# A change to a kernel

A Trainium2 kernel in Tile. Each change is traced through the code before it is run; then its result is given, and at the end why.

## The inputs

From the reference program:

~~~python
D_MODEL = 1024
BATCH = 1
SEQ = 128
DEPTH = 2
DEC_BATCH = 1
DEC_SEQ = 512
PAST_LEN = 128
GRID_W = 64
CHUNK = 128
Q_BLOCK = 128
A_WIDTH = D_MODEL // 2
A_GROUPS = 4
A_GC = A_WIDTH // A_GROUPS
HEAD_DIM = 64
N_Q = (D_MODEL // 2) // HEAD_DIM
N_KV = N_Q // 4
GQA = N_Q // N_KV
Q_W = N_Q * HEAD_DIM
KV_W = N_KV * HEAD_DIM
ROPE_THETA = 10000.0
C_HEAD = 64
C_WIDTH = D_MODEL // 2
C_HEADS = C_WIDTH // C_HEAD
DECAY_LORA = 64
AAA_LORA = 64
GATE_LORA = 128
N_DIR = 2
RWKV_FEAT = 3 * C_WIDTH + DECAY_LORA + AAA_LORA
GN_EPS = 64e-5
N_BRANCH = 3
D_FF = 4 * D_MODEL
ALPHA = (2 * DEPTH) ** 0.25
BETA = (8 * DEPTH) ** -0.25
IN_SIZES = (A_WIDTH, A_WIDTH, Q_W, KV_W, KV_W, 3 * C_WIDTH, N_DIR * (DECAY_LORA + AAA_LORA), GATE_LORA, N_BRANCH * D_MODEL)
IN_COLS = A_WIDTH * 2 + Q_W + 2 * KV_W + 3 * C_WIDTH + N_DIR * (DECAY_LORA + AAA_LORA) + GATE_LORA + N_BRANCH * D_MODEL
kernel_name = 'hybrid_diffusion_gmlp_gqa_rwkv7_step'
_first_inputs = setup_inputs
~~~

The reference program's inputs, by name, type and shape:

~~~text
x_prompt: float32 [1, 128, 1024]
x_sample: float32 [1, 512, 1024]
cache_k: float32 [1, 2, 128, 2, 64]
cache_v: float32 [1, 2, 128, 2, 64]
state_wkv: float32 [1, 2, 2, 8, 64, 64]
c: float32 [1, 1024]
c_ctx: float32 [1024]
w_ada: float32 [2, 1024, 6144]
b_ada: float32 [2, 6144]
w_in: float32 [2, 1024, 6784]
sgu_ln_g: float32 [2, 512]
sgu_ln_b: float32 [2, 512]
sgu_w: float32 [2, 4, 128, 128]
sgu_b: float32 [2, 4, 128]
q_norm: float32 [2, 64]
k_norm: float32 [2, 64]
rwkv_mu: float32 [2, 2, 1664]
rwkv_w0: float32 [2, 2, 512]
rwkv_w2: float32 [2, 2, 64, 512]
rwkv_a0: float32 [2, 2, 512]
rwkv_a2: float32 [2, 2, 64, 512]
rwkv_k_k: float32 [2, 512]
rwkv_k_a: float32 [2, 512]
rwkv_r_k: float32 [2, 8, 64]
rwkv_g2: float32 [2, 128, 512]
rwkv_lnx_g: float32 [2, 512]
rwkv_lnx_b: float32 [2, 512]
w_branch: float32 [2, 3, 512, 1024]
w_out: float32 [2, 1024, 1024]
ln1_g: float32 [2, 1024]
ln1_b: float32 [2, 1024]
w_up: float32 [2, 1024, 4096]
w_down: float32 [2, 4096, 1024]
ln2_g: float32 [2, 1024]
ln2_b: float32 [2, 1024]
~~~

## The kernel

This version passes the check below. Parts that the changes do not touch are left out, as marked.

~~~python
import math
from contextlib import ExitStack
from itertools import chain, islice
import numpy as np
import concourse.bass as bass
import concourse.tile as tile
from concourse import mybir
from concourse._compat import with_exitstack
F32 = mybir.dt.float32
F32R = mybir.dt.float32r
AF = mybir.ActivationFunctionType
ALU = mybir.AluOpType
AX = mybir.AxisListType
D = 1024
DEPTH = 2
NP, NS = 128, 512
NTOK = NP + NS
NT = NTOK // 128
HALF = NTOK // 2
KT = D // 128
ALPHA = (2 * DEPTH) ** 0.25
KAPPA = 0.5 * math.exp(-0.5)
NCH = NTOK // 64
NI = 2 * NCH
CG = 11
POOLT = (3,)
PRO = (1, 0, 1)
ORDER = ((0, 1), (1, 1), (0, 1), (-1, 1), (-1, 1), (0, 1), (1, 1))
GORD = (((0, 4), (4, 4), (8, 2)), ((8, 2), (4, 4), (0, 4)))
HORD = (((8, 2), (4, 4), (0, 4)), ((0, 4), (4, 4), (8, 2)))
WORD = (((8, 2), (0, 8)), ((0, 8), (8, 2)))
LASTP = (0, 1, 2)
DVEK, PREX = (5, 5), True
EARLY = 2
ADAR, FIRST = (12, 3), 5
RS, AFW = (), 512
FILL, FILLA, NG, CUT = 1, 4, 24, 256
K13 = ["e0", "e1", "e2", "e3", "e4", "w", "w", "Ld", "ec", "bon", "bon", "Y0", "Y1"]
RAWB, WB = 3, 3
class Two(list):
    cut = HALF
    def of(self, h, x):
        return x[:, self.cut:NTOK] if h else x[:, 0:self.cut]
    def at(self, h):
        return self[h][:, 0:NTOK - self.cut if h else self.cut]
class Net:
    def __init__(self, ctx, tc, a, outs, depth):
        self.tc, self.nc, self.a, self.outs, self.depth = tc, tc.nc, a, outs, depth
        P = lambda **k: ctx.enter_context(tc.tile_pool(**k))
# ... lines 50 to 52 left out
        self.w = P(name="w", bufs=2)
        self.big = P(name="big", bufs=2)
        self.kp = P(name="kp", bufs=1)
        self.sm = P(name="sm", bufs=2)
        self.dram = P(name="dram", bufs=1, space=bass.MemoryType.DRAM)
# ... lines 58 to 63 left out
    def nm(self, s):
        self.n += 1
        return f"{s}{self.n}"
    def K(self, tag, dt=F32, n=640):
        return self.kp.tile([128, n], dt, tag=tag, name=self.nm(tag), bufs=2 if tag in ("w", "bon", "f", "P", "Q") else 1,
                            padded_shape=[128, 650])
    def even16(self):
        k = [self.K(t, F32R) for t in K13]
        r = self.rav([128, 3, NTOK], F32R)
        return k[:9] + [r[:, 0], r[:, 1], r[:, 2]] + k[9:]
    def odd16(self):
        slots = [self.L([128, 6, NTOK], F32R), self.L([128, 6, NTOK], F32R), self.rav([128, 3, NTOK], F32R)]
        return [s[:, i, :] for s in slots for i in range(s.shape[1])] + [self.big1("R1", [128, NTOK], F32R)]
    def rav(self, shape, dt=F32):
        return self.big.tile(shape, dt, tag="RAV", name=self.nm("RAV"))
    def A(self, s="pa", which=None):
        if which is None:
            self.turn = which = 1 - self.turn
        return Two([self.bank(2 * which + h, s) for h in range(2)])
    def bank(self, i, s):
        return self.psA.tile([128, 512], F32, tag=f"A{i}", name=self.nm(s))
    def D(self, s="pd"):
        return self.psD.tile([128, 512], F32, tag="D", name=self.nm(s))
    def Sp(self, s="ps"):
        return self.psS.tile([128, 512], F32, tag="S", name=self.nm(s))
    def B(self, s="pb"):
        return self.psB.tile([128, 512], F32, tag="B", name=self.nm(s))
    def S(self, shape, s="s", dt=F32, bufs=None):
        return self.sm.tile(shape, dt, tag=s, name=self.nm(s), **({"bufs": bufs} if bufs else {}))
    def L(self, shape, dt=F32):
        return self.big.tile(shape, dt, tag="L", name=self.nm("L"), padded_shape=None)
    def big1(self, tag, shape, dt=F32):
        return self.big.tile(shape, dt, tag=tag, name=self.nm(tag), bufs=1)
    def load(self, out, in_):
        self.nc.sync.dma_start(out=out, in_=in_)
    def wsplit(self, src, extra=False):
        return [self.whalf(src[:, 512 * i:512 * i + 512], extra) for i in range(2)]
    def whalf(self, src, extra=False):
        nc = self.nc
        raw = self.w.tile([128, 512], F32, tag="raw", name=self.nm("raw"), bufs=RAWB)
# ... lines 104 to 108 left out
        else:
            hi = self.w.tile([128, 512], F32R, tag="hi", name=self.nm("hi"), bufs=WB)
            lo = self.w.tile([128, 512], F32R, tag="lo", name=self.nm("lo"), bufs=WB)
        self.split(raw, hi, lo)
        return hi, lo
    def mm_k(self, ps, w, k, x):
        c = slice(128 * (k % 4), 128 * (k % 4) + 128)
        for h in range(2):
            for p, (w_, x_) in enumerate(((w[0], x[0]), (w[0], x[1]), (w[1], x[0]))):
                self.nc.tensor.matmul(ps[h][:, 0:HALF], w_[:, c], x_[:, HALF * h:HALF * h + HALF],
                                      start=(k == 0 and p == 0), stop=(k == KT - 1 and p == 2))
    def mm_fm(self, ps, wb, xs, halves=(0, 1)):
        nc = self.nc
        n = len(xs)
        for h in halves:
            for k, (xh, xl) in enumerate(xs):
                hi, lo = wb[k // 4]
                c = slice(128 * (k % 4), 128 * (k % 4) + 128)
                for p, (w, x) in enumerate(((hi, xh), (hi, xl), (lo, xh))):
                    nc.tensor.matmul(ps.at(h), w[:, c], ps.of(h, x), start=(k == 0 and p == 0), stop=(k == n - 1 and p == 2))
# ... lines 129 to 150 left out
    def tm_out(self):
        a, b = self.A("tm"), self.five("tm")
        return [a[t % 2][:, 256 * (t // 2):256 * (t // 2) + 256] for t in range(4)] + [b[:, 0:256]]
    def wtm(self, src):
        return [b for kh in range(2) for b in self.wsplit(src[kh].rearrange("p k c -> p (k c)"))]
    def mm_tm(self, out, wbs, xs):
        nc = self.nc
        n = len(xs)
        for k, t in [(k, t) for k in range(n) for t in range(NT)]:
            xh, xl = xs[k]
            hi, lo = wbs[k // 2]
            c = slice(256 * (k % 2), 256 * (k % 2) + 256)
            ts = slice(128 * t, 128 * t + 128)
            alone = t == 4
            for p, (x, w) in enumerate(((xh, hi), (xh, lo), (xl, hi))):
                nc.tensor.matmul(out[t], x[:, ts], w[:, c], start=(k == 0 and p == 0 and (alone or t < 2)),
                                 stop=(k == n - 1 and p == 2 and (alone or t > 1)))
    def tm_last(self, srcs, xs, slots):
# ... lines 169 to 180 left out
        for t in range(NT):
            ts = slice(128 * t, 128 * t + 128)
            for cb in range(2):
                o = out[t][:, 256 * cb:256 * cb + 256]
                for k in range(n):
# ... lines 186 to 188 left out
                    for p, (x, w) in enumerate(((xh, hi), (xh, lo), (xl, hi))):
                        nc.tensor.matmul(o, x[:, ts], w[:, c], start=(k == 0 and p == 0), stop=(k == n - 1 and p == 2))
            yield t, out[t]
    def ev(self, ps, t):
        return [(ps.of(h, t), ps.at(h)) for h in range(2)]
    def split(self, x, hi, lo):
        self.nc.scalar.activation(hi, x, AF.Copy)
        self.nc.vector.tensor_sub(lo, x, hi.bitcast(F32))
    def consts(self):
        nc, a = self.nc, self.a
        c = self.c = {}
        cT = self.const.tile([128, KT, 2], F32, name="cT")
        self.load(cT, a["cT"])
        sg = self.const.tile([128, KT, 2], F32, name="c_sg")
# ... lines 203 to 209 left out
        c["neghalf"] = self.const.tile([128, 16], F32, name="neghalf")
        nc.gpsimd.memset(c["neghalf"], -0.5)
    def consts2(self, names):
        nc, a, c = self.nc, self.a, self.c
        for name in names:
            narrow = name in ("maskf", "maskr", "E")
            t = self.K("f") if narrow else self.const.tile(list(a[name].shape), F32, name=f"c_{name}")
            if narrow:
                n = math.prod(a[name].shape[1:])
                t = t[0:a[name].shape[0], 0:n]
                self.load(t, a[name].rearrange("p a b -> p (a b)") if name == "E" else a[name])
                c[name] = self.const.tile(list(a[name].shape), mybir.dt.bfloat16, name=f"c_{name}")
                nc.gpsimd.tensor_copy(c[name].rearrange("p a b -> p (a b)") if name == "E" else c[name], t)
            else:
                self.load(t, a[name])
                c[name] = t
        if "ident" in names:
            c["one"] = self.const.tile([128, 64], F32, name="one")
            nc.gpsimd.memset(c["one"], 1.0)
            c["neg"] = self.const.tile([128, 128], F32R, name="neg")
            nc.vector.tensor_scalar(c["neg"], c["ident"], 0.0, -1.0, ALU.mult, ALU.add)
            c["wl"] = self.const.tile([128, 2, 128], F32R, name="wl")
            for i in range(2):
                nc.gpsimd.memset(c["wl"].bitcast(F32)[64 - 64 * i:128 - 64 * i, i], 0.0)
        if "E" in names:
            c["scanf"] = self.const.tile([128, NTOK], mybir.dt.bfloat16, name="scanf")
            nc.gpsimd.memset(c["scanf"], 1.0)
            nc.gpsimd.memset(c["scanf"][:, ::64], 0.0)
    def rstd(self, out, var, eps, n, scale=1.0):
        nc = self.nc
        (nc.vector if n in RS else nc.gpsimd).tensor_scalar(out, var, scale, eps, ALU.mult, ALU.add)
        nc.gpsimd.tensor_tensor(out=out, in0=out, in1=self.c["neghalf"][:, 0:n], op=ALU.pow)
    def ada_block(self, l, cb, acc, ws, tmp=None):
        nc, a, cs = self.nc, self.a, self.c["silu"]
        for k in range(KT):
            if k:
# ... lines 246 to 259 left out
        ps = self.D("ada")
# ... lines 261 to 272 left out
    def layer_params(self, l):
# ... lines 274 to 276 left out
        def new(shape, s):
            return self.lay.tile(shape, F32, tag=s, name=self.nm(s))
# ... lines 279 to 290 left out
        for src, dst, m, b in (("w0", "w0h", 0.5, 0.0), ("a0", "a0h", 0.5, 0.0), ("k_k", "nkk", -1.0, 0.0),
                               ("k_k", "hkk", 0.5, 0.0), ("k_a", "hka", 0.5, 0.0), ("k_a", "oka", -0.5, 1.0)):
            c[dst] = new([128, c[src].shape[1]], dst)
            nc.gpsimd.tensor_scalar(c[dst], c[src], m, b, ALU.mult, ALU.add)
    def scale_bias(self, l, sh, sc, g=None, b=None):
        nc, c = self.nc, self.lc[l]
        scale, bias = self.S([128, KT, 2], "hsc", bufs=2), self.S([128, KT, 2], "hbi", bufs=2)
        nc.vector.tensor_scalar(scale, c[f"mod{sc}"], 1.0, None, ALU.add)
        if True:
            gb = lambda t: t.unsqueeze(2).to_broadcast([128, KT, 2])
            nc.vector.tensor_tensor(out=bias, in0=scale, in1=gb(b), op=ALU.mult)
            nc.vector.tensor_add(bias, bias, c[f"mod{sh}"])
            nc.vector.tensor_tensor(out=scale, in0=scale, in1=gb(g), op=ALU.mult)
        return scale, bias
    def h4(self):
        return self.hp_.tile([128, 4, NTOK], F32R, tag="h", name=self.nm("h"))
    def new_hT(self):
        g = [(self.h4(), self.h4()) for _ in range(2)]
        return g, [(g[k // 4][0][:, k % 4, :], g[k // 4][1][:, k % 4, :]) for k in range(KT)]
# ... lines 310 to 332 left out
        cs = [self.K("P"), self.K("P")]
# ... lines 334 to 387 left out
    def attn_core(self, l):
# ... lines 389 to 391 left out
        def bank():
            turn[0] ^= 1
            return self.bank(2 + turn[0], "at")
        for g in range(2):
            kk = self.big1("F6", [128, 2, 768], F32R)
            kh, kl = kk[:, 0], kk[:, 1]
            V = self.big1("V", [128, 6, 64])
# ... lines 399 to 416 left out
            for t in range(NT):
# ... lines 418 to 449 left out
                for k in range(nk):
# ... lines 451 to 456 left out
                    PT = self.K("Q")[:, 0:512] if k else den
# ... lines 458 to 465 left out
                    nc.tensor.matmul(o[64 * h:64 * h + 64, 256:512], c["one"], d4[:, h], start=True, stop=True)
# ... lines 467 to 513 left out
    def ln_stats(self, x, nch, eps):
        nc = self.nc
        st = self.S([128, 2, 6], "bn")
        n = x.shape[1] // nch
        for i in range(nch):
            nc.vector.bn_stats(st[:, i, :], x[:, n * i:n * i + n])
        mv = self.S([128, 2], "mv")
        nc.vector.bn_aggr(mv, st[:, 0:nch, :].rearrange("p a b -> p (a b)"))
        rs, nm = self.S([128, 1], "rsd"), self.S([128, 1], "nmr")
        self.rstd(rs, mv[:, 1:2], eps, 1)
        nc.vector.scalar_tensor_tensor(nm, mv[:, 0:1], -1.0, rs, ALU.mult, ALU.mult)
        return rs, nm
    def pad_evac(self, raw, ps):
        nc = self.nc
        nc.gpsimd.memset(raw[:, 0:1], 0.0)
        nc.gpsimd.memset(raw[:, 129:130], 0.0)
        nc.gpsimd.memset(raw[:, 642:643], 0.0)
        nc.scalar.activation(raw[:, 1:129], ps[0][:, 0:128], AF.Copy)
        nc.scalar.activation(raw[:, 130:2 + ps.cut], ps[0][:, 128:ps.cut], AF.Copy)
        nc.scalar.activation(raw[:, 2 + ps.cut:642], ps.at(1), AF.Copy)
    def shift(self, d, raw, mu, omu, dst):
        nc = self.nc
        for s0, n0, n1 in ((1, 0, 128), (130, 128, 640)):
            n = n1 - n0
            o = dst(n0, n1)
            nb = s0 + (1 if d else -1)
            v = (lambda ap: ap.rearrange("p (c t) -> p c t", t=64)) if len(o.shape) == 3 else (lambda ap: ap)
            nc.scalar.activation(o, v(raw[:, s0:s0 + n]), AF.Copy, scale=omu)
            nc.vector.scalar_tensor_tensor(o, v(raw[:, nb:nb + n]), mu, o, ALU.mult, ALU.add)
    def rwkv_proj(self, l, hT, tiles, pre=()):
        nc, a, c, lc = self.nc, self.a, self.c, self.lc[l]
        outs = self.fm_blocks([a["win_f"][l, i].rearrange("p k c -> p (k c)") for i in tiles], hT, tiles[0] == 0 and not pre, pre)
        for i, ps in zip(tiles, outs):
# ... lines 547 to 582 left out
    def head_pair(self, l, hp):
        nc, a, lc = self.nc, self.a, self.lc[l]
        s = {}
        s["bon"] = self.K("bon")
        s["Y"] = {}
        self.hs[hp] = s
        return s
# ... lines 590 to 623 left out
    def unit(self, l, hp, d):
# ... lines 625 to 633 left out
        raw = self.K("w", n=643)
        self.load(raw, self.rk[l][3 + 3 * hp + 0])
        self.shift(d, raw, col(mu, m(0)), col(omu, m(0)), lambda n0, n1: r[:, n0:n1])
        raw = self.K("w", n=643)
# ... lines 638 to 672 left out
        one, last = (0, 64) if d == 0 else (64, 0)
        nc.gpsimd.memset(ec[:, :, one:one + 1], 1.0)
        nc.scalar.activation(ec[:, :, own], ch(cw), AF.Exp, scale=-KAPPA)
        edge = self.S([128, NCH], "edge", bufs=2)
        nc.gpsimd.tensor_copy(edge, ec[:, :, last])
        nc.scalar.activation(cw, cw, AF.Exp, scale=KAPPA)
        yield
        RAV = self.rav([128, NCH, 3, 64])
        BK = self.big.tile([128, NCH, 2, 64], F32, tag="BK", name=self.nm("BK"), bufs=1)
        raw = self.K("w", n=643)
# ... lines 683 to 693 left out
        nc.vector.tensor_tensor(out=Kv, in0=ch(ta), in1=ch(cw), op=ALU.mult)
        nc.scalar.activation(k, k, AF.Square, scale=col(lc["k_k"], hp))
        ss = self.K("e4")[0:2, 0:640]
        s4 = ss.rearrange("h (f c t) -> h c f t", f=2, t=32)
        ps = self.B("ss")
        for h in range(2):
            nc.tensor.matmul(ps[64 * h:64 * h + 2, 0:HALF], c["blk1"][:, 129:131], k[:, HALF * h:HALF * h + HALF], start=True, stop=True)
        for h in range(2):
            nc.scalar.activation(s4[:, 5 * h:5 * h + 5], ps[64 * h:64 * h + 2, 0:HALF].rearrange("p (c f t) -> p c f t", f=2, t=32), AF.Copy)
        ssd = self.dram.tile([2, NCH, 2, 32], F32, name=self.nm("ssd"))
        self.load(ssd.rearrange("f c h t -> h (f c) t"), ss.rearrange("h (g t) -> h g t", t=32))
        nc.vector.scalar_tensor_tensor(r, r, col(lc["r_k"], hp), ta, ALU.mult, ALU.mult)
        rb = r if d else bon
        rb3 = ch(rb)
        for h in range(2):
            ps = self.B("bo")
            nc.tensor.matmul(ps[:, 0:HALF], c["blk1"][:, 0:128], r[:, HALF * h:HALF * h + HALF], start=True, stop=True)
            s0 = slice(5 * h, 5 * h + 5)
            nc.vector.tensor_tensor(out=rb3[:, s0, :], in0=ps[:, 0:HALF].rearrange("p (c t) -> p c t", t=64), in1=Vv[:, s0, :], op=ALU.mult)
        if d:
            nc.gpsimd.tensor_tensor(out=bon, in0=bon, in1=r, op=ALU.add)
        yield
        G = self.units["G", d] = self.units.get(("G", d)) or self.L([128, NCH, 6, 64])
        Ga = G[:, :, 4:6, :]
        mask = c["maskf" if d == 0 else "maskr"]
        for c0, n in GORD[d]:
            pg = [self.B("g"), self.B("g")]
            for j in range(n):
                for h in range(2):
                    pr = slice(64 * h, 64 * h + 64)
                    nc.tensor.matmul(pg[h][:, 128 * j:128 * j + 128], BK[pr, c0 + j].rearrange("p s t -> p (s t)"),
                                     RAV[pr, c0 + j, 0:2, :].rearrange("p s t -> p (s t)"), start=True, stop=True)
            for h in range(2):
                nc.vector.tensor_tensor(out=G[:, c0:c0 + n, 3:6:2, :] if h else G[:, c0:c0 + n, 1:5:3, :],
                                        in0=pg[h][:, 0:128 * n].rearrange("p (c s n) -> p c s n", s=2, n=64),
                                        in1=mask.rearrange("p (s n) -> p s n", s=2).unsqueeze(1).to_broadcast([128, n, 2, 64]), op=ALU.mult)
        for c0, n in GORD[d]:
            pk = self.B("bk")
            for j in range(n):
                nc.tensor.transpose(pk[:, 128 * j:128 * j + 128], BK[:, c0 + j].rearrange("p s t -> p (s t)"), c["ident"])
            kv = pk[:, 0:128 * n].rearrange("p (c h k) -> p c h k", c=n, h=2)
            nc.scalar.activation(G[:, c0:c0 + n, 0:4:2, :], kv, AF.Copy)
        yield
        ad = self.dram.tile([2, NI, 32, 32], F32, name=self.nm("ad"))
        for f in range(2):
            fs = slice(32 * f, 32 * f + 32)
            for h in range(2):
                self.load(ad[f].rearrange("(c h) s t -> s c h t", h=2)[:, :, h, :], Ga[fs, :, h, fs])
        NB = 2 * NI
        raw = self.big.tile([3 * NB, 1024], F32, tag="ab", name=self.nm("ab"))
        n2 = self.S([3 * NB, 32], "n2")
        for g in range(3):
            gs = slice(g * NB, g * NB + NB)
            self.load(raw[gs], ad.rearrange("f i s t -> (f i) (s t)"))
            self.load(n2[gs], ssd.rearrange("f c h t -> (f c h) t"))
        nc.vector.tensor_scalar(n2, n2, 1e-24, None, ALU.max)
        nc.vector.reciprocal(n2, n2)
        Am = raw.rearrange("p (s t) -> p s t", s=32)
        nc.vector.tensor_tensor(out=Am, in0=Am, in1=n2.unsqueeze(1).to_broadcast([3 * NB, 32, 32]), op=ALU.mult)
        nc.gpsimd.memset(raw[:, 0:1024:33], 1.0)
        T = self.S([3 * NB, CG, 32], "T", bufs=2)
        Pm = self.S([3 * NB, CG, 32], "Pm", bufs=2)
        nc.vector.tensor_tensor(out=T, in0=c["E"], in1=n2.unsqueeze(1).to_broadcast([3 * NB, CG, 32]), op=ALU.mult)
        on_pool = u % 8 in POOLT
        eng = nc.gpsimd if on_pool else nc.vector
        for q in range(31):
            i, js = (q, slice(q + 1, 32)) if d == 0 else (31 - q, slice(0, 31 - q))
            sh = [3 * NB, CG, 31 - q]
            p = Pm[:, :, 0:31 - q]
            eng.tensor_tensor(out=p, in0=T[:, :, i:i + 1].to_broadcast(sh), in1=Am[:, i, js].unsqueeze(1).to_broadcast(sh), op=ALU.mult)
            eng.tensor_tensor(out=T[:, :, js], in0=T[:, :, js], in1=p, op=ALU.add)
        Tr = self.S([3 * NB, 32, CG], "Pm", bufs=2)
        nc.vector.tensor_copy(Tr, T.rearrange("p c i -> p i c"))
        td = self.dram.tile([2, NI, 32, 32], F32, name=self.nm("td"))
        tr = self.dram.tile([NI, 32, 32], F32, name=self.nm("tr"))
        tdv = td.rearrange("f i s t -> (f i) s t")
        for g in range(3):
            w = min(CG, 32 - CG * g)
            self.load(tdv[:, CG * g:CG * g + w, :], T[g * NB:g * NB + NB, 0:w, :])
            p0 = g * NB + d * NI
            self.load(tr[:, :, CG * g:CG * g + w], Tr[p0:p0 + NI, :, 0:w])
        yield
        X = self.units["X"] = self.units.get("X") or self.big1("X", [128, NI, 128])
        X4 = X.rearrange("p (c h) n -> p c h n", h=2)
        XA = X.rearrange("p (c h) (b n) -> p c (h b) n", h=2, b=2)[:, :, ::3, :]
        for c0, n in HORD[d]:
            ps = self.B("av")
            for j in range(n):
                nc.tensor.transpose(ps[:, 128 * j:128 * j + 128], RAV[:, c0 + j, 1:3, :].rearrange("p s t -> p (s t)"), c["ident"])
            pv = ps[:, 0:128 * n].rearrange("p (c h k) -> p c h k", c=n, h=2)
            for h in range(2):
                kc, vc = slice(64 * h, 64 * h + 64), slice(64 - 64 * h, 128 - 64 * h)
                nc.scalar.activation(XA[kc, c0:c0 + n, h, :], pv[0:64, :, h], AF.Copy)
                nc.scalar.activation(X4[64:128, c0:c0 + n, h, vc], pv[64:128, :, h], AF.Copy)
        for c0, n in WORD[d]:
            ps = self.B("w")
            for j in range(n):
                for h in range(2):
                    i = 2 * (c0 + j) + h
                    vc = slice(64 - 64 * h, 128 - 64 * h)
                    nc.tensor.matmul(ps[64 * h:64 * h + 64, 64 * j:64 * j + 64], Ga[64:128, c0 + j, h, :], X[64:128, i, vc], start=True, stop=True)
            for h in range(2):
                pr = slice(64 * h, 64 * h + 64)
                nc.scalar.activation(XA[pr, c0:c0 + n, 1 - h, :], ps[pr, 0:64 * n].rearrange("p (c k) -> p c k", c=n), AF.Copy)
        nc.gpsimd.memset(Ga[64:128], 0.0)
        for h in range(2):
            for f in range(2):
                self.load(Ga[64 * h + 32 * f:64 * h + 32 * f + 32, :, h, 32 * f:32 * f + 32], td[f].rearrange("(c h) s t -> s c h t", h=2)[:, :, h, :])
        yield
        a_, b_ = (0, 32) if d == 0 else (32, 0)
        fa, fb = slice(a_, a_ + 32), slice(b_, b_ + 32)
        ra, rb_ = ([slice(64 * h + o, 64 * h + o + 32) for h in range(2)] for o in (a_, b_))
        R1 = self.big1("R1", [128, NI * 32]).rearrange("p (i t) -> p i t", t=32)
        Z = R1
        self.load(R1[fa], tr.rearrange("i t s -> t i s"))
        ps = self.B("z1")
        for c_ in range(NCH):
            for h in range(2):
                nc.tensor.matmul(ps[rb_[h], 32 * c_:32 * c_ + 32], Ga[fa, c_, h, fb], R1[fa, 2 * c_ + h, :], start=True, stop=True)
        for h in range(2):
            nc.scalar.activation(Z[rb_[h], 0:NCH, :], ps[rb_[h], 0:32 * NCH].rearrange("p (i n) -> p i n", n=32), AF.Copy)
        nc.gpsimd.memset(Ga[0:64, :, 1, :], 0.0)
        ps = self.B("z2")
        for c_ in range(NCH):
            for h in range(2):
                nc.tensor.matmul(ps[ra[h], 32 * c_:32 * c_ + 32], Z[rb_[h], c_, :], Ga[rb_[h], c_, h, fb], start=True, stop=True)
        for h in range(2):
            nc.scalar.activation(Ga[ra[h], :, h, fb], ps[ra[h], 0:32 * NCH].rearrange("p (i n) -> p i n", n=32), AF.Copy)
        for c0, n in ((0, 2), (2, 4), (6, 4)) if d == 0 else ((6, 4), (0, 2), (2, 4)):
            ps = self.B("tx")
            for j in range(n):
                nc.tensor.matmul(ps[:, 128 * j:128 * j + 128].rearrange("p (b n) -> p b n", b=2), Ga[:, c0 + j].rearrange("p h n -> p (h n)"), XA[:, c0 + j], start=True, stop=True)
            for h in range(2):
                nc.scalar.activation(X4[0:64, c0:c0 + n, h, :], ps[64 * h:64 * h + 64, 0:128 * n].rearrange("p (i n) -> p i n", n=128), AF.Copy)
            nc.gpsimd.memset(XA[64:128, c0:c0 + n], 0.0)
        for c0 in (0, 2, 4, 6, 8) if d == 0 else (8, 0, 6, 4, 2):
            ps = self.B("xp")
            for j in range(2):
                for h in range(2):
                    i = 2 * (c0 + j) + h
                    o = 256 * j + 128 * h
                    nc.tensor.matmul(ps[:, o:o + 128], X[:, i, :], G[:, c0 + j, 2 * h:2 * h + 2, :].rearrange("p s n -> p (s n)"), start=True, stop=True)
            p5 = ps.rearrange("p (c h s n) -> p c h s n", c=2, h=2, s=2)
            for h in range(2):
                kr, vr = slice(64 * h, 64 * h + 64), slice(64 - 64 * h, 128 - 64 * h)
                sc, yc = h, 1 - h
                o4 = G[:, c0:c0 + 2, 2 * h:2 * h + 2]
                nc.vector.tensor_tensor(out=o4[kr, :, sc], in0=p5[kr, :, h, 0],
                                        in1=c["ident"][kr, kr].unsqueeze(1).to_broadcast([64, 2, 64]), op=ALU.add)
                nc.vector.tensor_tensor(out=o4[kr, :, yc], in0=p5[kr, :, h, 1], in1=R[kr, c0:c0 + 2, :], op=ALU.add)
            for h in range(2):
                vr = slice(64 - 64 * h, 128 - 64 * h)
                sc, yc = h, 1 - h
                o4 = G[:, c0:c0 + 2, 2 * h:2 * h + 2]
                nc.scalar.activation(o4[vr, :, sc], p5[vr, :, h, 0], AF.Copy)
                nc.scalar.activation(o4[vr, :, yc], p5[vr, :, h, 1], AF.Copy)
        yield
        Y = pair["Y"][d] = self.K(f"Y{d}")
        St = self.S([128, 2, 2, 64], "q1k", bufs=2)
# ... lines 853 to 885 left out
    def gates(self, l, hT):
        nc, a = self.nc, self.a
        for i in range(24):
            wb = self.wsplit(a["win_f"][l, 19 + i].rearrange("p k c -> p (k c)"))
            ps = self.A("gl", 0 if i < NG else None)
            self.mm_fm(ps, wb, hT)
            t = self.K("f")
            for o, p in self.ev(ps, t):
                nc.scalar.activation(o, p, AF.Tanh, scale=0.5)
            self.load(self.gate[l][i], t)
            yield
# ... lines 897 to 917 left out
        gs = []
# ... lines 919 to 927 left out
    def merge_a(self, l):
        xa = self.branch_in(l, 0)
        for dp in range(4):
            for dt, g in enumerate(self.gated(l, 0, dp, xa)):
                self.load(self.part[l][2 * dp + dt], g)
            yield
    def merge_b(self, l):
        nc = self.nc
        xb = self.branch_in(l, 1)
        for dp in range(4):
            gb = self.gated(l, 1, dp, xb)
            for dt in range(2):
                acc = self.K("f")
                self.load(acc, self.part[l][2 * dp + dt])
                nc.gpsimd.tensor_tensor(out=acc, in0=acc, in1=gb[dt], op=ALU.add)
                self.load(self.part[l][2 * dp + dt], acc)
            yield
# ... lines 945 to 963 left out
    def res_start(self, l, which, xsrc):
        r = self.Res()
        nc, a = self.nc, self.a
        r.l, r.which = l, which
        X, BK, F6 = self.big1("X", [128, 2, 1024]), self.big1("BK", [128, 1024]), self.big1("F6", [128, 1024])
        r.y = [X[:, 0], X[:, 1], BK, F6, self.big.tile([128, 1024], F32, tag="ab", name=self.nm("y"))]
        r.st = self.S([128, NT, 4, 6], "rst", bufs=1)
        return r
    def res_rows(self, r, xsrc):
        nc, a = self.nc, self.a
        ln = "ln1" if r.which == 0 else "ln2"
        if r.which == 0:
            L = self.L([128, 7, 512])
            half = [L[:, i] for i in range(7)] + [self.big.tile([128, 512], F32, tag="ab", name=self.nm("row"))]
# ... lines 978 to 987 left out
    def res_x(self, r, t):
        for h in range(2):
            hs = slice(512 * h, 512 * h + 512)
            x = self.K(K13[8 + (2 * t + h) % 5])[:, 0:512]
            self.load(x, r.x(t)[:, hs])
            yield x, r.y[t][:, hs], h
    def res_add(self, r, t, cb, ps):
        nc = self.nc
        cs = slice(256 * cb, 256 * cb + 256)
        y = r.y[t][:, cs]
        tmp = self.S([128, 256], "q1k", bufs=2)
        nc.vector.tensor_tensor(out=tmp, in0=ps, in1=r.g[0 if t == 0 else 1][cb // 2][:, 256 * (cb % 2):256 * (cb % 2) + 256], op=ALU.mult)
        if r.which == 0:
            nc.vector.scalar_tensor_tensor(y, y, ALPHA, tmp, ALU.mult, ALU.add)
        else:
            nc.vector.tensor_add(y, y, tmp)
        nc.vector.bn_stats(r.st[:, t, cb, :], y)
# ... lines 1005 to 1009 left out
        rs, nm = self.S([128, 1], "rsd"), self.S([128, 1], "nmr")
# ... lines 1011 to 1045 left out
    def out_proj(self, l, mx, xsrc, xdst):
# ... lines 1047 to 1060 left out
        L = self.L([128, 7, 512], F32R)
# ... lines 1062 to 1064 left out
    def mlp(self, l, hT, xsrc, xdst, nxt, side):
        nc, a = self.nc, self.a
        r = self.res_start(l, 1, xsrc)
        NPC = 4
        for pc in range(NPC):
# ... lines 1070 to 1098 left out
            for cb in range(4):
                cs = slice(256 * cb, 256 * cb + 256)
                if pc == NPC - 1 and cb == 2:
                    R = self.rav([128, 3, NTOK], F32R)
# ... lines 1103 to 1126 left out
        for b, ps in enumerate(pss):
# ... lines 1128 to 1137 left out
    def ada_in(self, blocks, acc, ws):
        turn = [0]
        def w():
            turn[0] += 1
            return ws[turn[0] % len(ws)]
        for l, cb in blocks:
            yield from self.ada_block(l, cb, acc, w, lambda: self.K("w")[:, 0:512])
            yield
    def ada(self, blocks):
        for l, cb in blocks:
            acc = self.big.tile([128, 2, 512], F32, tag="ab", name=self.nm("acc"))
            yield from self.ada_block(l, cb, acc, lambda: self.K("P")[:, 0:512])
            yield
    def spread(self, main, n, side, m):
        i = 0
        for _ in main:
            i += 1
            for _ in range(m * i // n - m * (i - 1) // n):
                next(side, None)
            yield
        for _ in side:
            pass
    def steps(self, side, n):
        for _ in range(n):
            if next(side, None) == "late":
                break
    def mix(self, *gens):
        n = max(c for _, c in gens)
        for i in range(n + 1):
            for g, c in gens:
                for _ in range((i + 1) * c // n - i * c // n):
                    next(g, None)
        for g, _ in gens:
            for _ in g:
                pass
    def run(self):
        nc, a, tc = self.nc, self.a, self.tc
        self.lc = {}
        dt = lambda s, n: self.dram.tile(s, F32, name=n)
# ... lines 1177 to 1198 left out
        self.layer_params(0)
        self.consts2(("ident", "blk1"))
        mods = self.lc[0]
        weights = lambda g: [self.whalf(win(i)[:, 512 * g:512 * g + 512], g == 1 and i < 2) for i in range(3)]
# ... lines 1203 to 1205 left out
        for g in range(2):
            for _ in first:
                pass
            gs = slice(4 * g, 4 * g + 4)
            nc.vector.tensor_scalar(sc[:, gs], mods["mod1"][:, gs], 1.0, None, ALU.add)
            hi, lo = hT[0][g]
            for q in range(4):
# ... lines 1213 to 1217 left out
            if g == 0:
                xload(1)
                wt = [(b, 0, 3, self.rav([128, 3, NTOK])[:, :, 0:512]) for b in range(2)]
                X = self.big1("X", [128, 5, 512])
                wt += [(0, 3, 3, X[:, 0:3]), (1, 3, 3, self.big1("F6", [128, 3, 512])),
                       (0, 6, 2, X[:, 3:5]), (1, 6, 2, self.big1("BK", [128, 2, 512]))]
                first = self.ada_first(1, wt)
                w1 = weights(1)
                next(first)
            for k in range(4 * g, 4 * g + 4):
                for ps, w in zip(pre, w1 if g else ws):
                    self.mm_k(ps, w, k, hT[1][k])
        self.consts2(("maskf", "maskr", "E"))
        hT = hT[1]
        for l in range(dp):
            end = l == dp - 1
            self.five = self.D
            if l == 0:
                X = self.big1("X", [128, 5, 512])
# ... lines 1237 to 1244 left out
            if l == 0:
                F6 = self.big1("F6", [128, 3, 512])
                side = self.ada_in([(0, cb) for cb in range(4 + EARLY, 10)], F6[:, 0:2], [F6[:, 2], self.big1("qs", [128, 512])])
            for i, _ in enumerate(chain(self.gates(l, hT), self.merge_a(l), self.merge_b(l))):
                if i >= ADAR[0]:
                    for _ in range(ADAR[1]):
                        next(side, None)
            for _ in side:
                pass
# ... lines 1254 to 1263 left out
PP = [("mu", 26), ("w0", 8), ("a0", 8), ("k_k", 4), ("k_a", 4), ("r_k", 4), ("lnx_g", 4), ("lnx_b", 4),
      ("ln1_g", 8), ("ln1_b", 8), ("ln2_g", 8), ("ln2_b", 8)]
def pack(x):
# ... lines 1267 to 1284 left out
    o["wbr"] = c(f("w_branch").reshape(dp, 3, 4, 128, 4, 2, 128).transpose(0, 1, 4, 3, 5, 2, 6))
    o["wout"] = c(f("w_out").reshape(dp, 2, 4, 128, 4, 256).transpose(0, 4, 1, 3, 2, 5))
    o["wup"] = c(f("w_up").reshape(dp, KT, 128, 32, 128).transpose(0, 3, 2, 1, 4))
    o["wdn"] = c(f("w_down").reshape(dp, 4, 2, 4, 128, 4, 256).transpose(0, 1, 5, 2, 4, 3, 6))
    col = lambda n: f(n).reshape(dp, -1, 128)
    mu = f("rwkv_mu")
    mk = mu[:, :, 0:1536].reshape(dp, 2, 3, 4, 128).transpose(0, 1, 3, 2, 4).reshape(dp, 24, 128)
    parts = [mk, mu[:, :, 1536:], col("rwkv_w0"), col("rwkv_a0"), col("rwkv_k_k"), col("rwkv_k_a"), col("rwkv_r_k"),
             col("rwkv_lnx_g"), col("rwkv_lnx_b"), col("ln1_g"), col("ln1_b"), col("ln2_g"), col("ln2_b")]
    o["pp"] = c(np.concatenate(parts, 1).transpose(0, 2, 1))
    o["sguT"] = c(f("sgu_w").transpose(0, 3, 1, 2))
    o["wa2"] = c(np.concatenate([f("rwkv_w2"), f("rwkv_a2")], 2))
    ck = f("cache_k")[0].transpose(0, 3, 2, 1)
    o["cacheT"] = c(np.concatenate([ck, ck], 1))
    o["s0"] = c(f("state_wkv")[0].transpose(0, 1, 2, 4, 3))
    return o
def shape_constants():
    f4 = np.float32
    o = {"ident": np.eye(128, dtype=f4)}
    b = np.zeros((128, 133), f4)
    b[:64, :64] = b[64:, 64:128] = 1
    b[:, 128] = 1
# ... lines 1307 to 1309 left out
    o["blk1"] = b
    s, t = np.arange(64)[:, None], np.arange(64)[None, :]
    for n, r, a in (("maskf", s <= t, s < t), ("maskr", s >= t, s > t)):
        m = np.concatenate([r, a], 1).astype(f4)
        o[n] = np.concatenate([m, m], 0)
    e = np.zeros((3, 2 * NI, CG, 32), f4)
    for g in range(3):
        for j in range(CG):
            if CG * g + j < 32:
                e[g, :, j, CG * g + j] = 1
    o["E"] = e.reshape(6 * NI, CG, 32)
    inv = f4(10000.0) ** (-np.arange(0, 32, 2, dtype=f4) / f4(32))
    cos, sin = np.ones((NTOK, 64), f4), np.zeros((NTOK, 64), f4)
    pos = np.arange(NS)
    for x, p in enumerate((pos // 64, pos % 64)):
        ang = p.astype(f4)[:, None] * inv[None, :]
        for h in range(2):
            cs = slice(32 * x + 16 * h, 32 * x + 16 * h + 16)
            cos[NP:, cs] = np.cos(ang)
            sin[NP:, cs] = np.sin(ang) * (1 if h else -1)
    for n, v in (("cos", cos), ("sin", sin)):
        o[n] = np.ascontiguousarray(v.reshape(NT, 128, 64).transpose(1, 0, 2))
    return o
@with_exitstack
def kernel_body(ctx: ExitStack, tc: tile.TileContext, a, outs, depth=DEPTH):
    Net(ctx, tc, a, outs, depth).run()
_OUTS = [("y_prompt", (1, NP, D)), ("y_sample", (1, NS, D)), ("new_k", (1, DEPTH, NP, 2, 64)),
         ("new_v", (1, DEPTH, NP, 2, 64)), ("new_s", (1, DEPTH, 2, 8, 64, 64))]
def kernel(**inputs):
# ... lines 1339 to 1342 left out
    for name, v in {**pack(inputs), **shape_constants()}.items():
        v = np.ascontiguousarray(v)
        arrays[f"in_{name}_dram"] = v
        a[name] = nc.dram_tensor(f"in_{name}_dram", v.shape, mybir.dt.from_np(v.dtype), kind="ExternalInput").ap()
    for name, shape in _OUTS:
        outs[name] = nc.dram_tensor(f"out_{name}_dram", shape, F32, kind="ExternalOutput").ap()
    with tile.TileContext(nc, schedule_with_timeline_sim=True) as tc:
        kernel_body(tc, a, outs)
    r = _run(nc, [arrays], core_ids=[0])
    return tuple(r.results[0][f"out_{name}_dram"] for name, _ in _OUTS)
~~~

## The check

Each version is built for the chip and then run in the instruction-level simulator with its race detector on. The run must end, and the outputs must be finite and agree with the reference within bounds. A version can fail by a data race, a semaphore race, a deadlock, NaN or inf, wrong values, a read of memory that it has not written, or a refusal by the build. The simulator fills memory that was never written with NaN and refuses most reads of bytes that still belong to an earlier tile. Tile gives a tile its slot at its first write; tiles of one tag take their slots in the order in which the code first writes them, while other ready work may be reordered; a deadlock over slots is found when the kernel is built.

## Change 1, to the kernel above

~~~diff
--- before.py
+++ after.py
@@ -22,8 +22,8 @@
 KAPPA = 0.5 * math.exp(-0.5)
 NCH = NTOK // 64
 NI = 2 * NCH
-CG = 11
-POOLT = (3,)
+SB = 16
+NB = 64 // SB
 PRO = (1, 0, 1)
 ORDER = ((0, 1), (1, 1), (0, 1), (-1, 1), (-1, 1), (0, 1), (1, 1))
 GORD = (((0, 4), (4, 4), (8, 2)), ((8, 2), (4, 4), (0, 4)))
@@ -212,7 +212,7 @@
     def consts2(self, names):
         nc, a, c = self.nc, self.a, self.c
         for name in names:
-            narrow = name in ("maskf", "maskr", "E")
+            narrow = name in ("maskf", "maskr", "E", "offd")
             t = self.K("f") if narrow else self.const.tile(list(a[name].shape), F32, name=f"c_{name}")
             if narrow:
                 n = math.prod(a[name].shape[1:])
@@ -694,14 +694,14 @@
         nc.vector.tensor_tensor(out=Kv, in0=ch(ta), in1=ch(cw), op=ALU.mult)
         nc.scalar.activation(k, k, AF.Square, scale=col(lc["k_k"], hp))
         ss = self.K("e4")[0:2, 0:640]
-        s4 = ss.rearrange("h (f c t) -> h c f t", f=2, t=32)
+        s4 = ss.rearrange("h (f c t) -> h c f t", f=NB, t=SB)
         ps = self.B("ss")
         for h in range(2):
             nc.tensor.matmul(ps[64 * h:64 * h + 2, 0:HALF], c["blk1"][:, 129:131], k[:, HALF * h:HALF * h + HALF], start=True, stop=True)
         for h in range(2):
-            nc.scalar.activation(s4[:, 5 * h:5 * h + 5], ps[64 * h:64 * h + 2, 0:HALF].rearrange("p (c f t) -> p c f t", f=2, t=32), AF.Copy)
-        ssd = self.dram.tile([2, NCH, 2, 32], F32, name=self.nm("ssd"))
-        self.load(ssd.rearrange("f c h t -> h (f c) t"), ss.rearrange("h (g t) -> h g t", t=32))
+            nc.scalar.activation(s4[:, 5 * h:5 * h + 5], ps[64 * h:64 * h + 2, 0:HALF].rearrange("p (c f t) -> p c f t", f=NB, t=SB), AF.Copy)
+        ssd = self.dram.tile([NB, NCH, 2, SB], F32, name=self.nm("ssd"))
+        self.load(ssd.rearrange("f c h t -> h (f c) t"), ss.rearrange("h (g t) -> h g t", t=SB))
         nc.vector.scalar_tensor_tensor(r, r, col(lc["r_k"], hp), ta, ALU.mult, ALU.mult)
         rb = r if d else bon
         rb3 = ch(rb)
@@ -734,44 +734,32 @@
             kv = pk[:, 0:128 * n].rearrange("p (c h k) -> p c h k", c=n, h=2)
             nc.scalar.activation(G[:, c0:c0 + n, 0:4:2, :], kv, AF.Copy)
         yield
-        ad = self.dram.tile([2, NI, 32, 32], F32, name=self.nm("ad"))
-        for f in range(2):
-            fs = slice(32 * f, 32 * f + 32)
+        ad = self.dram.tile([NB, NI, SB, SB], F32, name=self.nm("ad"))
+        for f in range(NB):
+            fs = slice(SB * f, SB * f + SB)
             for h in range(2):
                 self.load(ad[f].rearrange("(c h) s t -> s c h t", h=2)[:, :, h, :], Ga[fs, :, h, fs])
-        NB = 2 * NI
-        raw = self.big.tile([3 * NB, 1024], F32, tag="ab", name=self.nm("ab"))
-        n2 = self.S([3 * NB, 32], "n2")
-        for g in range(3):
-            gs = slice(g * NB, g * NB + NB)
-            self.load(raw[gs], ad.rearrange("f i s t -> (f i) (s t)"))
-            self.load(n2[gs], ssd.rearrange("f c h t -> (f c h) t"))
+        ab = self.big.tile([NB * NI, 4, SB, SB], F32, tag="ab", name=self.nm("ab"))
+        Am, T, Pm, Tr = (ab[:, i] for i in range(4))
+        n2 = self.S([NB * NI, SB], "n2")
+        self.load(Am.rearrange("p s t -> p (s t)"), ad.rearrange("f i s t -> (f i) (s t)"))
+        self.load(n2, ssd.rearrange("f c h t -> (f c h) t"))
         nc.vector.tensor_scalar(n2, n2, 1e-24, None, ALU.max)
         nc.vector.reciprocal(n2, n2)
-        Am = raw.rearrange("p (s t) -> p s t", s=32)
-        nc.vector.tensor_tensor(out=Am, in0=Am, in1=n2.unsqueeze(1).to_broadcast([3 * NB, 32, 32]), op=ALU.mult)
-        nc.gpsimd.memset(raw[:, 0:1024:33], 1.0)
-        T = self.S([3 * NB, CG, 32], "T", bufs=2)
-        Pm = self.S([3 * NB, CG, 32], "Pm", bufs=2)
-        nc.vector.tensor_tensor(out=T, in0=c["E"], in1=n2.unsqueeze(1).to_broadcast([3 * NB, CG, 32]), op=ALU.mult)
-        on_pool = u % 8 in POOLT
-        eng = nc.gpsimd if on_pool else nc.vector
-        for q in range(31):
-            i, js = (q, slice(q + 1, 32)) if d == 0 else (31 - q, slice(0, 31 - q))
-            sh = [3 * NB, CG, 31 - q]
-            p = Pm[:, :, 0:31 - q]
-            eng.tensor_tensor(out=p, in0=T[:, :, i:i + 1].to_broadcast(sh), in1=Am[:, i, js].unsqueeze(1).to_broadcast(sh), op=ALU.mult)
-            eng.tensor_tensor(out=T[:, :, js], in0=T[:, :, js], in1=p, op=ALU.add)
-        Tr = self.S([3 * NB, 32, CG], "Pm", bufs=2)
+        sh = [NB * NI, SB, SB]
+        nc.vector.tensor_tensor(out=Am, in0=Am, in1=n2.unsqueeze(1).to_broadcast(sh), op=ALU.mult)
+        nc.vector.tensor_tensor(out=T, in0=c["E"], in1=n2.unsqueeze(1).to_broadcast(sh), op=ALU.mult)
+        for q in range(SB - 1):
+            i, js, cs = (q, slice(q + 1, SB), slice(0, q + 1)) if d == 0 else (SB - 1 - q, slice(0, SB - 1 - q), slice(SB - 1 - q, SB))
+            sh = [NB * NI, q + 1, SB - 1 - q]
+            p = Pm[:, cs, 0:SB - 1 - q]
+            nc.vector.tensor_tensor(out=p, in0=T[:, cs, i:i + 1].to_broadcast(sh), in1=Am[:, i, js].unsqueeze(1).to_broadcast(sh), op=ALU.mult)
+            nc.vector.tensor_tensor(out=T[:, cs, js], in0=T[:, cs, js], in1=p, op=ALU.add)
         nc.vector.tensor_copy(Tr, T.rearrange("p c i -> p i c"))
-        td = self.dram.tile([2, NI, 32, 32], F32, name=self.nm("td"))
-        tr = self.dram.tile([NI, 32, 32], F32, name=self.nm("tr"))
-        tdv = td.rearrange("f i s t -> (f i) s t")
-        for g in range(3):
-            w = min(CG, 32 - CG * g)
-            self.load(tdv[:, CG * g:CG * g + w, :], T[g * NB:g * NB + NB, 0:w, :])
-            p0 = g * NB + d * NI
-            self.load(tr[:, :, CG * g:CG * g + w], Tr[p0:p0 + NI, :, 0:w])
+        td = self.dram.tile([NB, NI, SB, SB], F32, name=self.nm("td"))
+        tr = self.dram.tile([NB, NI, SB, SB], F32, name=self.nm("tr"))
+        for o, t in ((tr, Tr), (td, T)):
+            self.load(o.rearrange("f i s t -> (f i) s t"), t)
         yield
         X = self.units["X"] = self.units.get("X") or self.big1("X", [128, NI, 128])
         X4 = X.rearrange("p (c h) n -> p c h n", h=2)
@@ -795,30 +783,46 @@
             for h in range(2):
                 pr = slice(64 * h, 64 * h + 64)
                 nc.scalar.activation(XA[pr, c0:c0 + n, 1 - h, :], ps[pr, 0:64 * n].rearrange("p (c k) -> p c k", c=n), AF.Copy)
-        nc.gpsimd.memset(Ga[64:128], 0.0)
+        R1 = self.big1("R1", [128, NCH * 64])
+        D, E = R1.rearrange("p (i t) -> p i t", t=SB * 2), R1.rearrange("p (c t) -> p c t", t=64)
+        W = self.S([128, NCH, 64], "tW", bufs=1)
+        nc.gpsimd.memset(D[0:64], 0.0)
+        nc.gpsimd.memset(W, 0.0)
+        for f in range(NB):
+            fs, gs = slice(SB * f, SB * f + SB), slice(SB * (f % 2), SB * (f % 2) + SB)
+            self.load(D[fs, :, gs], tr[f].rearrange("i t s -> t i s"))
+        for f in range(NB):
+            fs = slice(SB * f, SB * f + SB)
+            for h in range(2):
+                self.load(W[64 * h + SB * f:64 * h + SB * f + SB, :, fs], td[f].rearrange("(c h) s t -> s c h t", h=2)[:, :, h, :])
+        yield
+        Z = self.S([128, NCH, 64], "tZ", bufs=1)
+        halves = ((0, 8), (8, 2))
+        for f in range(2):
+            fs = slice(32 * f, 32 * f + 32)
+            ps = self.B("z1")
+            for j in range(NCH):
+                for h in range(2):
+                    nc.tensor.matmul(ps[64 * h:64 * h + 64, 32 * j:32 * j + 32], Ga[fs, j, h, :], D[fs, 2 * j + h, :], start=True, stop=True)
+            nc.vector.tensor_tensor(out=Z[:, :, fs], in0=ps[:, 0:32 * NCH].rearrange("p (c t) -> p c t", t=32),
+                                    in1=c["offd"][:, fs].unsqueeze(1).to_broadcast([128, NCH, 32]), op=ALU.mult)
         for h in range(2):
-            for f in range(2):
-                self.load(Ga[64 * h + 32 * f:64 * h + 32 * f + 32, :, h, 32 * f:32 * f + 32], td[f].rearrange("(c h) s t -> s c h t", h=2)[:, :, h, :])
-        yield
-        a_, b_ = (0, 32) if d == 0 else (32, 0)
-        fa, fb = slice(a_, a_ + 32), slice(b_, b_ + 32)
-        ra, rb_ = ([slice(64 * h + o, 64 * h + o + 32) for h in range(2)] for o in (a_, b_))
-        R1 = self.big1("R1", [128, NI * 32]).rearrange("p (i t) -> p i t", t=32)
-        Z = R1
-        self.load(R1[fa], tr.rearrange("i t s -> t i s"))
-        ps = self.B("z1")
-        for c_ in range(NCH):
-            for h in range(2):
-                nc.tensor.matmul(ps[rb_[h], 32 * c_:32 * c_ + 32], Ga[fa, c_, h, fb], R1[fa, 2 * c_ + h, :], start=True, stop=True)
-        for h in range(2):
-            nc.scalar.activation(Z[rb_[h], 0:NCH, :], ps[rb_[h], 0:32 * NCH].rearrange("p (i n) -> p i n", n=32), AF.Copy)
-        nc.gpsimd.memset(Ga[0:64, :, 1, :], 0.0)
-        ps = self.B("z2")
-        for c_ in range(NCH):
-            for h in range(2):
-                nc.tensor.matmul(ps[ra[h], 32 * c_:32 * c_ + 32], Z[rb_[h], c_, :], Ga[rb_[h], c_, h, fb], start=True, stop=True)
-        for h in range(2):
-            nc.scalar.activation(Ga[ra[h], :, h, fb], ps[ra[h], 0:32 * NCH].rearrange("p (i n) -> p i n", n=32), AF.Copy)
+            nc.gpsimd.memset(Ga[64 * h:64 * h + 64, :, 1 - h, :], 0.0)
+        for r in range(NB - 1):
+            x, end = E if r else W, r == NB - 2
+            for c0, n in halves:
+                cs = slice(c0, c0 + n)
+                ps = self.B("z2")
+                for j in range(n):
+                    for h in range(2):
+                        hr = slice(64 * h, 64 * h + 64)
+                        nc.tensor.matmul(ps[hr, 64 * j:64 * j + 64], Z[hr, c0 + j, :], x[hr, c0 + j, :], start=True, stop=True)
+                pv = ps[:, 0:64 * n].rearrange("p (c t) -> p c t", t=64)
+                if not end:
+                    nc.scalar.activation(E[:, cs, :], pv, AF.Copy)
+                for h in range(2 if end else 1):
+                    hr = slice(64 * h, 64 * h + 64) if end else slice(0, 128)
+                    nc.vector.tensor_tensor(out=Ga[hr, cs, h, :] if end else W[hr, cs, :], in0=pv[hr], in1=W[hr, cs, :], op=ALU.add)
         for c0, n in ((0, 2), (2, 4), (6, 4)) if d == 0 else ((6, 4), (0, 2), (2, 4)):
             ps = self.B("tx")
             for j in range(n):
@@ -1227,7 +1231,7 @@
             for k in range(4 * g, 4 * g + 4):
                 for ps, w in zip(pre, w1 if g else ws):
                     self.mm_k(ps, w, k, hT[1][k])
-        self.consts2(("maskf", "maskr", "E"))
+        self.consts2(("maskf", "maskr", "E", "offd"))
         hT = hT[1]
         for l in range(dp):
             end = l == dp - 1
@@ -1312,12 +1316,9 @@
     for n, r, a in (("maskf", s <= t, s < t), ("maskr", s >= t, s > t)):
         m = np.concatenate([r, a], 1).astype(f4)
         o[n] = np.concatenate([m, m], 0)
-    e = np.zeros((3, 2 * NI, CG, 32), f4)
-    for g in range(3):
-        for j in range(CG):
-            if CG * g + j < 32:
-                e[g, :, j, CG * g + j] = 1
-    o["E"] = e.reshape(6 * NI, CG, 32)
+    o["E"] = np.broadcast_to(np.eye(SB, dtype=f4), (NB * NI, SB, SB))
+    j = np.arange(64) // SB
+    o["offd"] = np.tile((j[:, None] != j[None, :]).astype(f4), (2, 1))
     inv = f4(10000.0) ** (-np.arange(0, 32, 2, dtype=f4) / f4(32))
     cos, sin = np.ones((NTOK, 64), f4), np.zeros((NTOK, 64), f4)
     pos = np.arange(NS)
~~~

### Trace

1. Hunks in order.
- Constants: `CG`, `POOLT` go; `SB = 16`, `NB = 4`; `NB * NI = 80`.
- `consts2`: "offd" is staged through `K("f")` and cast to bf16.
- `s4`, `ssd`: norms regrouped as 4 blocks of 16; `ssd` is [4, 10, 2, 16].
- Inversion: `ad` [4, 20, 16, 16]; one "ab" tile [80, 4, 16, 16] holds `Am, T, Pm, Tr`; `n2` [80, 16]; 15 trips on VectorE; diagonal memset, tags "T", "Pm" removed; `td`, `tr` [4, 20, 16, 16].
- Assembly: `R1` [128, 640] viewed as `D` and `E`; new tags "tW", "tZ" [128, 10, 64]; new z1 and z2 matmuls on tag "B"; new memsets of `Ga`.
- `run`: loads "offd".
- `shape_constants`: `E` is eye(16) on 80 rows; `offd` is [128, 64].

2. Constants. For "offd", `n = 64`, `t[0:128, 0:64]`, loaded and copied without rearrange; for "E", `n = 256` on 80 rows. `SB` and `NB` are module names; the local `NB = 2 * NI` is removed, so `f=NB` early in `unit` reads the global. Whether lines left out use `CG` or `POOLT` is not shown. Shapes agree.

3. Norms. `ss` column is f·160 + c·16 + t. The PSUM half holds 320 tokens = 5 chunks × 4 × 16, written to `s4[:, 5h:5h+5]`. `ss` as `h (g t)` has g = f·10 + c, matching `h (f c) t`. `n2` row (f c h) = f·20 + 2c + h, equal to row (f i) of `ad` with i = 2c + h. Aligned.

4. Inversion. `Am`, `n2` are written by DMA on rows 0..79 before use; `T` by `E * n2`, so T[c, c] = n2[c]. For d = 0, q = 0: i = 0, js = 1..15, cs = 0..0, sh [80, 1, 15]. q = 7: cs 0..7, js 8..15. q = 14: cs 0..14, js 15. Rows c > i have T[c, i] = 0, so the narrowing drops only zero terms. For d = 1, q = 0: i = 15, js 0..14, cs 15; q = 14: i = 1, js 0, cs 1..15. `p` is written before each add reads it. Does the removed `memset(raw[:, 0:1024:33], 1.0)` matter? `js` never contains i, so the diagonal of `Am` is unread. With N = diag(n2) and A the block, T = N + T·A·N, so T = (N⁻¹ − A)⁻¹ per block. All operands start at partition 0.

5. "ab" slot: 4·256·4 = 4096 bytes, as before. `Tr` is fully written before the store to `tr`.

6. `D` and `W`. `D` is [128, 20, 32], memset on partitions 0..63. f = 0: rows 0..15, columns 0..15; f = 1: rows 16..31, columns 16..31; f = 2: rows 32..47, columns 0..15; f = 3: rows 48..63, columns 16..31. `tr[f][i, t, s] = T[s, t]`, so D[t, s] = T[s, t]: the block diagonal transposed, zeros elsewhere. `W[64h + 16f + s, c, 16f + t] = T[s, t]`, on top of a full memset. Memset and DMA on one tile are ordered by the tile's tracked writes. Only `D[0:64]` is read in z1.

7. z1 values. `Ga[0:64, j, h, :]` still holds the masked Gram values, since no DMA overwrites `Ga` now; rows 64..127 are consumed by the "w" matmuls earlier. out[m, n] = Σ_k A[k, m]·D[k, n] = Σ_k T[s, k]·A[k, m] = (TA)[s, m] with s = 32f + n. So Z = (TA)ᵀ, partition m, column s, head h on partitions 64h. `offd[m, s]` removes same-block entries; T is block diagonal, so this equals T·A_off =: M. Columns used: 32·10 = 320 ≤ 512, all 128 partitions written.

8. z1 banks. Within one `ps`, all matmuls read partitions `fs`, one row tile, with columns at 0 and 64. f = 0 (rows 0..31) and f = 1 (rows 32..63) take separate `self.B("z1")` tiles. The Trainium skill, "PSUM — Partial Sum Buffer", states that different column tiles may share a bank while different row tiles may not. Separate live tiles, or a reused slot released after the VectorE read, keep these apart.

9. z2 values. out = Zᵀ·x = M·x. r = 0: E = MT, W = T + MT. r = 1: x = E, E = M²T, W adds it. r = 2: M³T + W goes to `Ga[hr, cs, h]`. M is strictly block triangular over 4 blocks, M⁴ = 0, so the sum is (I − M)⁻¹T = (T⁻¹ − A_off)⁻¹, the full inverse; the sign agrees with the removed code's T_a·A·T_b corner. halves (0, 8), (8, 2): 512 and 128 columns. `E` on all 128 partitions is written in r = 0 before r = 1 reads it, after z1's reads of `D` in the same tile. The cross halves of `Ga` are zeroed by the two memsets after z1's reads. Layout for "tx" equals the old one. The loop rebinds `r`; the printed lines use `R` afterwards, and lines 853 to 885 are left out.

10. z2 banks. h = 0 reads rows 0..63 and writes partitions 0..63; h = 1 reads rows 64..127 and writes partitions 64..127, same `ps`, same columns, back to back. Is this a row-tile collision? The same page reports the collision for different row tiles in one bank × quadrant; here `ps[hr, ...]` gives quadrants 0–1 against 2–3. The general warning is worded per bank, so this is the exposed access. The removed z2 wrote `ps[ra[h]]` from rows `rb_[h]`, for d = 0 row tiles 32 and 96 into partitions 0 and 64 of one bank: the same disjoint-quadrant arrangement. That is only corroboration; the closing fact is the disjoint `hr`. Each matmul is `start=True, stop=True`, so cleared bits hurt no open group.

11. Readers of `ps`. ScalarE's copy and VectorE's add both read `pv`; same-bank accesses of two engines within one tile are serialized by the tile framework. One PSUM input per VectorE instruction; `in1` and `out` start on the same partition.

12. Slots across the `yield`. `R1`, "tW" (bufs 1) are now first written before a `yield` and read after it. If a second unit reached its memset of `R1` while the first still had traced reads ahead, a slot cycle could close. `X` (bufs 1, cached in `self.units`) is first written in that same stage and lives longer, which suggests the driver does not overlap these stages; `rwkv` is left out, so this is not settled. `odd16` also uses "R1" at 2560 bytes, the same size.

13. Space. Removed: "T" 2·1408 and "Pm" 2·1408 = 5632, `c_E` 704, `n2` 2·128. Added: "tW" 2560, "tZ" 2560, `c_E` 512, `c_offd` 128, `n2` 2·64. 6592 out, 5888 in: smaller.

14. DMA shape. `D[fs, :, gs]` from `tr` runs 16 contiguous elements on both sides; `W` likewise; the stores `(f i) s t` read contiguous 1024-byte rows. No partition step lies in a later dimension.

15. Weighing. No certain fault is traced. Possible ones: a slot cycle on "R1"/"tW" from the unseen driver, a bank report in z2, accuracy of the series. The riskiest printed access is the z2 matmul pair, closed by `hr = slice(64 * h, 64 * h + 64)` on the output. The version should pass.

Verdict before the run: it passes the check (chance of passing: 77 in 100).

### Result

The version passed the check. It also gave the right result on a Trainium2 chip.

## Why change 1 passed

A near version failed with a data race:

~~~text
PsumBankConflict: PSUM bank conflict (core 0): PE WRITE(z1358_2273) and the earlier PE WRITE(z1358_2273) both use PSUM bank 7, partitions 0-31, and nothing orders them: the earlier instruction is PE instruction #945 and engine PE is only synchronized with PE instructions through #923. PSUM collision: two Tensor Engine matmuls from different row tiles (stationary operands at SBUF partitions 0 and 32, tiling mode 32x64) write the same PSUM bank quadrant (partitions 0-63 and 0-63) without ordering. The PE array runs different row tiles of one tiling mode concurrently; on trn2 this is NRT error 1004 (PSUM_COLLISION) at 4 or more fp32 columns per matmul and silently wrong sums at 1-2 columns.
[cut]
~~~

From that version to this one:

~~~diff
--- before.py
+++ after.py
@@ -799,14 +799,12 @@
         Z = self.S([128, NCH, 64], "tZ", bufs=1)
         halves = ((0, 8), (8, 2))
-        for c0, n in halves:
+        for f in range(2):
+            fs = slice(32 * f, 32 * f + 32)
             ps = self.B("z1")
-            for j in range(n):
-                for f in range(2):
-                    for h in range(2):
-                        o = 64 * j + 32 * f
-                        nc.tensor.matmul(ps[64 * h:64 * h + 64, o:o + 32], Ga[32 * f:32 * f + 32, c0 + j, h, :],
-                                         D[32 * f:32 * f + 32, 2 * (c0 + j) + h, :], start=True, stop=True)
-            nc.vector.tensor_tensor(out=Z[:, c0:c0 + n, :], in0=ps[:, 0:64 * n].rearrange("p (c t) -> p c t", t=64),
-                                    in1=c["offd"].unsqueeze(1).to_broadcast([128, n, 64]), op=ALU.mult)
+            for j in range(NCH):
+                for h in range(2):
+                    nc.tensor.matmul(ps[64 * h:64 * h + 64, 32 * j:32 * j + 32], Ga[fs, j, h, :], D[fs, 2 * j + h, :], start=True, stop=True)
+            nc.vector.tensor_tensor(out=Z[:, :, fs], in0=ps[:, 0:32 * NCH].rearrange("p (c t) -> p c t", t=32),
+                                    in1=c["offd"][:, fs].unsqueeze(1).to_broadcast([128, NCH, 32]), op=ALU.mult)
         for h in range(2):
             nc.gpsimd.memset(Ga[64 * h:64 * h + 64, :, 1 - h, :], 0.0)
~~~

The weakest place is the z1 group. The rule comes from the Trainium skill, "PSUM — Partial Sum Buffer", and the message agrees: TensorE writes from different row tiles of one tiling mode into one bank × quadrant, without ordering, collide.

In the near version `for f in range(2)` sat inside one `ps = self.B("z1")`. Its stationary operands `Ga[32 * f:32 * f + 32, ...]` started at partitions 0 and 32, and both wrote `ps[64 * h:64 * h + 64, o:o + 32]`. For h = 0 that is partitions 0-63 twice, as the message reports for z1358_2273 in bank 7, mode 32x64. Disjoint columns `o` gave no protection.

The passing version puts `for f in range(2):` outside `ps = self.B("z1")`. Each tile is then fed only from `fs`, one row tile, into 32 × 10 = 320 columns. The two tiles either hold different banks or share a slot released after the VectorE read.

z2 mixes row tiles 0 and 64 in one bank, but `ps[hr, ...]` sends them to partitions 0-63 and 64-127. The skill quotes AWS's wider per-bank wording; its measured collision and the message are per bank × quadrant. The chip run gave the right result with this arrangement.

The trace in hindsight. Step 8 decided it: one row tile per `self.B("z1")` tile, the line the near version lacked. Step 10 closed z2 by the disjoint `hr`; step 15 ranked z2 as riskiest, while the near version failed in z1. Step 12 guessed from `X` about the left-out `rwkv` driver; steps 2 and 9 named left-out lines (uses of `CG`, `POOLT`, the rebound `r`). The pass settles these: no slot cycle on "R1" or "tW", no bank report in z2, no harm from rebinding `r`, and the series within bounds.

To carry over. When a change packs small matmuls into one PSUM tile, list each one's stationary start partition and output partitions. Two different row tiles of one tiling mode writing the same 32-partition quadrant of one bank without ordering collide even at disjoint columns.
